# A change to a kernel

A Trainium2 kernel in raw Bass. Each change is traced through the code before it is run; then its result is given, and at the end why.

## The inputs

From the reference program:

~~~python
D_MODEL = 1024
BATCH = 1
SEQ = 512
DEPTH = 2
GRID_W = 64
CTX_LEN = 256
HEAD_DIM = 64
EPS = 1e-6
HG_HEADS = 4
HG_DK = 64
HG_DV = 64
HG_WIDTH = HG_HEADS * HG_DK
HG_CHUNK = 64
SWA_HEADS = 6
SWA_KV_HEADS = 2
SWA_GROUP = SWA_HEADS // SWA_KV_HEADS
SWA_WINDOW = 128
SWA_BLOCK = 128
ROPE_BASE = 10000.0
NAT_HEADS = 6
NAT_ROWS = 8
NAT_COLS = 16
NAT_QCOLS = 16
NAT_SLAB = 32
MIX_WIDTH = HG_WIDTH + SWA_HEADS * HEAD_DIM + NAT_HEADS * HEAD_DIM
PROJ_SPLITS = (HG_WIDTH,) * 5 + (SWA_HEADS * HEAD_DIM, SWA_KV_HEADS * HEAD_DIM, SWA_KV_HEADS * HEAD_DIM) + (NAT_HEADS * HEAD_DIM,) * 3
PROJ_WIDTH = sum(PROJ_SPLITS)
PEER_HEADS = 8
PEER_NKEYS = 128
PEER_EXPERTS = PEER_NKEYS * PEER_NKEYS
PEER_DK = 256
PEER_TOPK = 16
PEER_BLOCK = 128
kernel_name = "hybrid_hgrn2_swa_natten_peer_dit"
_drawn_inputs = setup_inputs
def setup_inputs(seed: int = 0) -> dict:
    key = jax.random.key(seed)
    ks = jax.random.split(key, 19)
    D = D_MODEL
    def n(k, shape, s):
        return jax.random.normal(k, shape, jnp.float32) * s
    return {
        "x": n(ks[0], (BATCH, SEQ, D), 1.0),
        "c": n(ks[1], (BATCH, D), 1.0),
        "ctx": n(ks[2], (BATCH, CTX_LEN, D), 1.0),
        "c_ctx": n(ks[3], (D,), 1.0),
        "w_mod": n(ks[4], (DEPTH, D, 6 * D), 0.5 * D ** -0.5),
        "b_mod": n(ks[5], (DEPTH, 6 * D), 0.01),
        "norm_mix_w": 1.0 + n(ks[6], (DEPTH, D), 0.02),
        "norm_ffn_w": 1.0 + n(ks[7], (DEPTH, D), 0.02),
        "w_in": n(ks[8], (DEPTH, D, PROJ_WIDTH), D ** -0.5),
        "hgrn_lb_logits": n(ks[9], (2, DEPTH, HG_WIDTH), 0.5),
        "hgrn_norm_w": 1.0 + n(ks[10], (DEPTH, HG_WIDTH), 0.02),
        "swa_sink": n(ks[11], (DEPTH, SWA_HEADS), 1.0),
        "nat_rpb": n(ks[12], (DEPTH, NAT_HEADS, 2 * NAT_ROWS - 1, 2 * NAT_COLS - 1), 0.5),
        "w_out": n(ks[13], (DEPTH, MIX_WIDTH, D), MIX_WIDTH ** -0.5),
        "peer_wq": n(ks[14], (DEPTH, D, PEER_HEADS * PEER_DK), D ** -0.5),
        "peer_subkeys": n(ks[15], (DEPTH, PEER_HEADS, 2, PEER_NKEYS, PEER_DK // 2), (PEER_DK // 2) ** -0.5),
        "peer_u": n(ks[16], (DEPTH, PEER_EXPERTS, D), D ** -0.5),
        "peer_v": n(ks[17], (DEPTH, PEER_EXPERTS, D), 0.5),
        "final_norm_w": 1.0 + n(ks[18], (D,), 0.02),
    }
def setup_inputs(seed=0):
    import zlib
    import numpy as np
    out = dict(_drawn_inputs(seed))
    spreads = {}
    factors = {'b_mod': 3.154,
     'norm_mix_w': 6.19,
     'norm_ffn_w': 12.89,
     'hgrn_lb_logits': 6.305,
     'hgrn_norm_w': 7.176,
     'swa_sink': 8.0,
     'nat_rpb': 3.878,
     'final_norm_w': 8.366}
    for name, (base, spread) in spreads.items():
        noise = np.random.default_rng([zlib.crc32(name.encode()), seed]).standard_normal(out[name].shape)
        drawn = base * np.exp(spread * noise) if base else spread * noise
        out[name] = __import__('jax').numpy.asarray(drawn.astype(out[name].dtype))
    for name, factor in factors.items():
        out[name] = (out[name] * factor).astype(out[name].dtype)
    return out
~~~

## The kernel

This version passes the check below. Parts that the changes do not touch are left out, as marked.

~~~python
import numpy as np
import concourse.bass as bass
from concourse import mybir
from contextlib import ExitStack
D = 1024
P = 128
KD = D // P
CTX, SEQ, DEPTH = 256, 512, 2
TOK = CTX + SEQ
NB = TOK // P
CB = CTX // P
GRID_W, GRID_H = 64, SEQ // 64
# ... lines 13 to 16 left out
TW = 256
# ... lines 18 to 20 left out
PASS = 2 * P
LEVELS = 7
# ... lines 23 to 61 left out
        at, due = 0.0, []
# ... lines 63 to 71 left out
    buf, prev, last = [], [], {}
# ... lines 73 to 78 left out
        last[j] = r
# ... lines 80 to 87 left out
def build(nc, d, out):
    with ExitStack() as ctx:
        def sb(name, shape, dt=F32):
            return ctx.enter_context(nc.sbuf_tensor(name, shape, dt))
        def sem(name):
            return ctx.enter_context(nc.semaphore(name))
# ... lines 94 to 100 left out
        small = sb("small", [P, 160])
# ... lines 102 to 111 left out
        h_high = nc.alloc_sbuf_tensor_at("h_high", [P, KD, TOK], F32R, offset=at_arena)
        h_low = nc.alloc_sbuf_tensor_at("h_low", [P, KD, TOK], F32R, offset=at_split)
        w_high = nc.alloc_sbuf_tensor_at("w_high", [P, HALVES, HALF_K, TW], F32R, offset=at_split + 4 * KD * TOK)
# ... lines 115 to 117 left out
        def view(start, *dims):
            size = int(np.prod(dims))
            assert start + size <= ARENA
            names = "abcde"[:len(dims)]
            spec = " ".join(names)
            flat = arena[:, start:start + size]
            if len(dims) == 1:
                return flat
            return flat.rearrange(f"p ({spec}) -> p {spec}", **dict(zip(names, dims)))
        bT = small[:, 0:64].rearrange("p (n s) -> p n s", s=2)
        nw = small[:, 64:64 + 16].rearrange("p (n k) -> p n k", n=2)
        ss = small[:, 130:136]
        rs = small[:, 136:142]
        lbx = small[:, 84:92].rearrange("p (d q l) -> p d q l", d=2, q=2)
        lbc = small[:, 92:100].rearrange("p (d q v) -> p d q v", d=2, q=2)
        lbt = small[:, 100:108].rearrange("p (d q l) -> p d q l", d=2, q=2)
        sink = small[:, 108:114]
        nm = small[:, 114:118]
        rsum = small[:, 118:122]
        esink = small[:, 146:150]
        rden = small[:, 150:154]
        lbst = small[:, 122:126].rearrange("p (d v) -> p d v", d=2)
        mxs = small[:, 126:130]
        den = small[:, 154:158]
        c0 = small[:, 130:146].rearrange("p (k s) -> p k s", s=2)
        hT = view(24576, KD, TOK)
        mix = view(6144, NB, D)
        hgF = view(12288, 6, TOK)
        hvg = view(16896, NB, 512)
        W = 19968
        z_s, q_s, k_s, lf_s, t_s = (view(W + i * TOK, TOK) for i in range(5))
# ... lines 149 to 163 stand in the diff
        rr = view(W + 3072, NB, 4)
        CST = ARENA - 1344
        masks = arena[:, CST:CST + 512].bitcast(U8).rearrange("p (d l t) -> p d l t", d=2, l=LEVELS + 1)
        cosT = view(CST + 512, 4, 32)
        sinT = view(CST + 640, 4, 32)
        swam = view(CST + 768, 2, P)
        natm = view(CST + 1024, GRID_W)
        hnw = view(CST + 1088, 256)
        Q12 = 12288
        q12 = view(Q12, 12 * TOK)
        k8 = view(21504, 8 * TOK)
# ... lines 175 to 178 left out
        qst = view(30720, TOK)
        Pm = [view(i * TOK, TOK) for i in range(2)]
        PT = [view((2 + i) * TOK, TOK) for i in range(2)]
        biast = [view(4 * TOK + i * 512, 512) for i in range(2)]
        mixT = view(0, KD, TOK)
# ... lines 184 to 189 left out
        def late_at(l, m):
            each = LATE[l] // 4
            dr = m // each % 2
            return slice(32 * dr, 32 * dr + 2), 6144 + m // (2 * each) * 2 * D + late_col(m % each)
# ... lines 194 to 218 left out
        GD = 4
# ... lines 220 to 262 left out
        FIRST_GATES = 7
# ... lines 264 to 282 left out
        pcol = small[:, 80:82]
        pint = small[:, 82:84].bitcast(U32)
        hx = [nc.dram_tensor(f"hx{i}", (PK * P * PASS, 1), F32).ap() for i in range(2)]
# ... lines 286 to 288 left out
        PS = [ctx.enter_context(nc.psum_tensor(f"PS{i}", [P, 1024], F32)) for i in range(4)]
        bank = [PS[i // 2][:, 512 * (i % 2):512 * (i % 2) + 512] for i in range(8)]
        s = {n: sem(n) for n in (
# ... lines 292 to 294 left out
            "proj_done", "ev_act", "ev_dve", "hg_absz", "hg_lsig", "hg_mix", "hg_mixed", "hg_karg", "hg_k",
            "hg_qarg", "hg_qexp", "hg_qk", "lv_diff", "lv_exp", "lv_ops", "lv_pe", "lv_used", "st_diff", "lv_first",
            "st_exp", "st_ops", "st_tr", "st_kht", "st_u", "st_hist", "st_out", "st_saved", "ro_ms", "ro_r",
# ... lines 298 to 322 left out
        def lv_halves(ap3, lv):
            H = 1 << lv
            v = ap3.rearrange("p c (b h) -> p c b h", h=2 * H)
            return v[:, :, :, 0:H], v[:, :, :, H:2 * H]
        def chunks3(ap):
            return ap.rearrange("p (c t) -> p c t", t=P)
        @block.sync
        def _(sp):
            tally = {"tiles": 0}
            def stream(src, count, width=TILE_F, dense=None):
                base = tally["tiles"]
# ... lines 334 to 354 left out
                tally["tiles"] += count
            def tiles(src, first, end):
                for j in range(first, end):
                    n = tally["tiles"]
                    if n >= SLOTS:
                        sp.wait_ge(s["slot_free"], n - SLOTS + 1)
                    sp.dma_start(ring[:, n % SLOTS, :], src[j]).then_inc(w_ready[n % SLOTS], 16)
                    tally["tiles"] += 1
            def products(l, f):
                base, q = tally["tiles"], tally.setdefault("products", 0)
# ... lines 365 to 400 left out
                tally["tiles"] += PK + WQ_TILES
# ... lines 402 to 420 left out
        def _(pool):
            t = {}
            end = staged(pool, t)
            def const(dst, src):
                pool.dma_start(dst, src).then_inc(s["consts_in"], 16)
# ... lines 426 to 435 left out
            for l in range(DEPTH):
# ... lines 437 to 439 left out
                for dst, src in ((bT, d["bT"][l]), (nw, d["nw"][l]),
# ... lines 441 to 444 left out
                    pool.dma_start(dst, src).then_inc(s["layer_in"], 16)
# ... lines 446 to 458 left out
                nb = NB - fb
                incl, excl = Bx[:, :, 1:P + 1], Bx[:, :, 0:P]
                for pr in range(2):
                    for dr in range(2):
                        def n_(per_dir, k):
                            return pr * (2 * per_dir) + (4 * l + dr) * per_dir + k
                        pool.wait_ge(s["hg_qk"], n_(1, 1))
                        for lv in range(1, LEVELS):
                            H = 1 << lv
                            if lv >= 2:
                                pool.wait_ge(s["lv_ops"], n_(LEVELS, lv - 1))
# ... lines 470 to 474 left out
                            pool.tensor_tensor(drt, ir if dr == 0 else after_, ref, ALU.subtract).then_inc(s["lv_diff"], 1)
# ... lines 476 to 485 left out
                def bias(h, qb, wait_value):
# ... lines 487 to 520 left out
                def take_activations(n, b, ks):
                    src, at = hx[(b - f0) // 2], eA[:, b % 2]
# ... lines 523 to 615 left out
                for r, (b, k) in enumerate(order):
# ... lines 617 to 621 left out
                    while homes and r >= due[homes[0][0] + 6]:
                        c, dst, src = homes.pop(0)
                        pool.wait_ge(s["gfull"], dn * PK + c)
                        pool.dma_start(dst, src).then_inc(s["gate_in"], 16)
# ... lines 626 to 636 left out
                if l + 1 < DEPTH:
                    for dst, b in ([(xrX[:, b - f0, :], b) for b in settled_inside(l)] + [(xr[:, i, :], b0 + i) for i in range(2)]
# ... lines 639 to 641 left out
                        pool.dma_start(d["xs"][b * P:(b + 1) * P, :], dst).then_inc(s["x_stored"], 16)
# ... lines 643 to 686 left out
        def halves_behind(its, at_item):
            own = [i for i, it in enumerate(its) if it[1] == its[at_item][1]]
# ... lines 689 to 691 left out
        def evacuate(op, item, ps):
            kind, tl, part = item
            if kind == "tok":
                b = part
                dst = (hvg[:, b, (tl - 3) * TW:(tl - 2) * TW] if tl < 5 else
# ... lines 697 to 704 left out
            for e in range(2):
                if ft < 3:
                    base = (6 + 2 * ft + e) * TOK
                    dst = q12[0:64, base + at:base + end_]
                else:
                    base = (2 + 2 * (ft - 3) + e) * TOK
                    dst = k8[0:64, base + at:base + end_]
# ... lines 712 to 714 left out
        def _(pe):
            t = {"tiles": 0, "items": 0}
# ... lines 717 to 720 left out
                pe.wait_ge(w_ready[sl], i * 16 + 16 * (t["tiles"] // SLOTS + 1))
            def turn_keys(l, b):
# ... lines 723 to 729 left out
                src = sqk[:, b, :] if b < CB else rqs[b % 2]
                for m in range(0 if b >= first_block(l) else 3, 4):
                    mm = pe.transpose(bank[6 + b % 2][:, m * P:(m + 1) * P], src[:, m * P:(m + 1) * P], ident[:, :])
# ... lines 733 to 741 left out
                    g = t["tiles"]
# ... lines 743 to 775 left out
                        t["tiles"] += 1
# ... lines 777 to 793 left out
            def attention(l, first, staged_before):
                us = flow(l)
                def scores(i):
# ... lines 797 to 803 left out
                    at = (head // 3) * TOK if kind == "swa" else (2 + head) * TOK
                    for c, t0, n in pieces(kind, j):
                        mm = pe.matmul(PS[i % 2][:, c:c + n], qst[:, (j + 2) * P:(j + 3) * P],
                                       k8[:, at + t0:at + t0 + n], start=True, stop=True)
                    mm.then_inc(s["scores_done"], 1)
                def trans(i):
# ... lines 810 to 813 left out
                    for c in range(width(kind, j) // P):
                        mm = pe.transpose(PS[2][:, c * P:(c + 1) * P], Pm[i % 2][:, c * P:(c + 1) * P], ident[:, :])
# ... lines 816 to 837 left out
            for l in range(DEPTH):
                fb = first_block(l)
                if l == 0:
                    pe.wait_ge(s["silu_done"], 1)
                    for n in range(FIRST):
                        pe.wait_ge(w_ready[n % SLOTS], 16 * (n // SLOTS + 1))
                        for k in range(KD):
                            mm = pe.matmul(PS[n // 4][0:2, (n % 4) * TW:(n % 4 + 1) * TW], sT[:, k, :],
                                           slot(n % SLOTS)[:, k, :], start=(k == 0), stop=(k == KD - 1))
                        mm.then_inc(s["slot_free"], 1)
                    t["tiles"] += FIRST
# ... lines 849 to 860 left out
                for pr in range(2):
                    for dr in range(2):
                        def n_(per_dir, k):
                            return pr * (2 * per_dir) + (4 * l + dr) * per_dir + k
                        def late_tile(j):
                            m = dr * each + j
                            g = t["tiles"] + m
                            pe.wait_ge(s["late_taken"], pr * (2 * each) + (l * LATE[0] + m + 1))
                            pe.wait_ge(w_ready[g % SLOTS], pr * (each // 2 * 16) + 16 * (g // SLOTS + 1))
# ... lines 870 to 873 left out
                            pe.wait_ge(s["late_done"], pr * (2 * each) + (l * LATE[0] + m + 1))
# ... lines 875 to 877 left out
                        pe.wait_ge(s["hg_qk"], n_(1, 1))
                        pe.wait_ge(s["hg_k"], n_(1, 1))
                        if n_(1, 0):
                            pe.wait_ge(s["st_saved"], n_(1, 0))
                        for e in range(2):
                            for c in range(fb, NB):
                                mm = pe.matmul(PS[1 + e][:, c * P:(c + 1) * P], k_s[64 * e:64 * e + 64, c * P:(c + 1) * P],
                                               q_s[64 * e:64 * e + 64, c * P:(c + 1) * P], start=True, stop=True)
                        mm.then_inc(s["lv_pe"], 1)
                        for lv in range(LEVELS):
# ... lines 888 to 896 stand in the diff
                        late_tile(each - 2)
# ... lines 898 to 904 stand in the diff
                        for c in range(NB):
                            mm = pe.transpose(PS[0][:, c * P:(c + 1) * P], Kh[:, c * P:(c + 1) * P], ident[:, :])
                        mm.then_inc(s["st_tr"], 1)
                        pe.wait_ge(s["st_kht"], n_(1, 1))
                        for c in range(NB):
                            mm = pe.matmul(PS[1][:, c * P:(c + 1) * P], KhT[:, c * P:(c + 1) * P],
                                           hvg[:, c, pr * P:pr * P + P], start=True, stop=True)
                        mm.then_inc(s["st_u"], 1)
                        late_tile(each - 1)
                        pe.wait_ge(s["st_hist"], n_(1, 1))
                        order = [0, 1, 2, 3, 4, 5] if dr == 0 else [1, 0, 5, 4, 3, 2]
# ... lines 916 to 924 left out
                t["tiles"] += LATE[l]
# ... lines 926 to 968 left out
                t["tiles"] += 4
# ... lines 970 to 988 left out
                        g = t["tiles"] + j
# ... lines 990 to 1014 left out
                        t["tiles"] += WQ_TILES
# ... lines 1016 to 1054 left out
                    t["tiles"] = base + meet * SLOTS
# ... lines 1056 to 1067 left out
                    t["tiles"] = base + PK + WQ_TILES
# ... lines 1069 to 1098 left out
                        pe.wait_ge(w_ready[sl], i * 16 + 16 * (t["tiles"] // SLOTS + 1))
# ... lines 1100 to 1144 left out
                    t["tiles"] += PK
# ... lines 1146 to 1148 left out
        def _(act):
# ... lines 1150 to 1152 left out
            def norm_scales(blocks, src, bufs, settled=None):
                base = t.get("norm", 0)
                n = len(blocks)
                for j, i in enumerate(settled or range(n)):
# ... lines 1157 to 1160 left out
                    act.activation(bufs[j % 2], src[:, i, :], ACT.Square, accum_out=ss[:, i:i + 1]
# ... lines 1162 to 1164 left out
                link(act.activation(rs[:, 0:n], ss[:, 0:n], ACT.Ln))
                act.activation(rs[:, 0:n], rs[:, 0:n], ACT.Exp, scale=-0.5).then_inc(s["rms_ready"], 1)
            def norm_columns(blocks, nidx, dst):
                base = t.get("norm", 0)
                for i, b in enumerate(blocks):
                    st = 1 if b < CB else 0
                    act.wait_ge(s["xT_done"], base + i + 1)
                    for k in range(4):
                        last = act.activation(dst[:, k, i * P:(i + 1) * P], bank[2 * ((base + i) % 2)][:, k * P:(k + 1) * P], ACT.Identity,
                                              scale=modA[:, nidx, k, st:st + 1], bias=modp[:, nidx * 16 + k, st:st + 1])
                    last.then_inc(s["hT_act"], 1)
                t["norm"] = base + len(blocks)
            def norm(blocks, src, nidx, bufs, dst):
                norm_scales(blocks, src, bufs)
                norm_columns(blocks, nidx, dst)
# ... lines 1180 to 1184 left out
                g, j = tile_at(t["tiles"], l, tl), half_at(l, tl) + half
# ... lines 1186 to 1191 left out
            def turned_keys(l, b):
                q12v = q12.rearrange("p (h t) -> p h t", t=TOK)
                k8v = k8.rearrange("p (h t) -> p h t", t=TOK)
                ps4 = bank[6 + b % 2].rearrange("p (m t) -> p m t", t=P)
                act.wait_ge(s["rope_T"], NB * l + b + 1)
                ts = slice(b * P, (b + 1) * P)
# ... lines 1198 to 1217 left out
            def attention(l, first):
                us = flow(l)
                def exps(i):
# ... lines 1221 to 1226 left out
                    if kind == "swa":
                        act.activation(esink[:, i % 4:i % 4 + 1], sink[:, head:head + 1], ACT.Exp, bias=nm[:, i % 4:i % 4 + 1])
                    act.activation(Pm[i % 2][:, 0:w], PS[i % 2][:, 0:w], ACT.Exp, bias=nm[:, i % 4:i % 4 + 1],
                                   accum_out=rsum[:, i % 4:i % 4 + 1]).then_inc(s["exp_done"], 1)
                def evac(i):
# ... lines 1232 to 1235 left out
                    act.activation(PT[i % 2][:, 0:w], PS[2][:, 0:w], ACT.Copy).then_inc(s["pt_ready"], 1)
# ... lines 1237 to 1245 left out
            act.activation(sT[:, :, :], sT[:, :, :], ACT.Exp).then_inc(s["set_a"], 1)
            act.activation(lbt, lbx, ACT.Exp).then_inc(s["set_a"], 1)
            act.wait_ge(s["set_v"], 3)
            act.activation(lbt[:, :, :, 1:2], lbt[:, :, :, 0:1], ACT.Ln).then_inc(s["set_a"], 1)
            for l in range(DEPTH):
# ... lines 1251 to 1258 left out
                    norm_scales(every, xk, xn, settled_inside(l - 1) + [NB - 2, NB - 1] + beside_dense(l - 1)[-1:])
                norm_columns(every, 0, hT)
                end(f"norm{l}")
                for i in range(0, KD, 2):
                    act.activation(h_high[:, i:i + 2, :], hT[:, i:i + 2, :], ACT.Copy).then_inc(s["h_hi"], 1)
                for half in range(2):
                    high_of_tile(l, 1, half)
# ... lines 1266 to 1283 stand in the diff
                            act.wait_ge(s["hg_mix"], pr * 2 + (dr + 1))
                            link(act.activation(t_s, t_s, ACT.Exp))
                            act.activation(t_s, t_s, ACT.Ln, bias=1.0).then_inc(s["hg_mixed"], 1)
                        def take_late(j):
                            m = dr * (LATE[l] // 4) + j
                            act.wait_ge(s["late_done"], pr * (LATE[l] // 2) + (l * LATE[0] + m + 1))
                            at = 6144 + late_col(j)
                            act.activation(arena[32 * dr:32 * dr + 2, pr * (2 * D) + at:pr * (2 * D) + at + TW],
# ... lines 1292 to 1295 left out
                        for lv in range(LEVELS):
                            if lv:
                                act.wait_ge(s["lv_diff"], n_(LEVELS - 1, lv))
                            else:
                                act.wait_ge(s["lv_first"], n_(1, 1))
                            act.activation(Dl[lv % 2][:, own], Dl[lv % 2][:, own], ACT.Exp).then_inc(s["lv_exp"], 1)
                            if each == 6 and lv in (3, 5):
                                take_late(2 + lv // 2 - 1)
                        act.wait_ge(s["st_diff"], n_(1, 1))
                        incl, excl = Bx[:, :, 1:P + 1], Bx[:, :, 0:P]
                        if dr == 0:
                            act.activation(chunks3(Qh)[:, fb:], incl[:, fb:], ACT.Exp)
                            act.activation(Kh, Dl[0], ACT.Exp)
                        else:
                            act.activation(chunks3(Kh), excl, ACT.Exp)
                            act.activation(Qh[:, own], Dl[0][:, own], ACT.Exp)
                        act.activation(Fd, Bx[:, :, P:P + 1].rearrange("p c o -> p (c o)"), ACT.Exp
# ... lines 1313 to 1318 stand in the diff
                for half in range(2):
                    high_of_tile(l, 5, half)
                act.wait_ge(s["ro_ms"], l + 1)
                link(act.activation(rr[:, fb:, :], rr[:, fb:, :], ACT.Ln))
                act.activation(rr[:, fb:, :], rr[:, fb:, :], ACT.Exp, scale=-0.5).then_inc(s["ro_r"], 1)
                act.wait_ge(s["ro_garg"], l + 1)
                link(act.activation(gT[:, fb:, :], gT[:, fb:, :], ACT.Exp))
                link(act.activation(gT[:, fb:, :], gT[:, fb:, :], ACT.Ln, bias=1.0))
                act.activation(gT[:, fb:, :], gT[:, fb:, :], ACT.Exp, scale=-1.0).then_inc(s["ro_g"], 1)
# ... lines 1328 to 1342 left out
                t["tiles"] += (FIRST if l == 0 else 0) + LATE[l] + IN_TILES + OUT_TILES
# ... lines 1344 to 1355 left out
                def gates():
                    ps_ = t.get("pass", 0)
                    for tb in range(2):
                        act.wait_ge(s["gexp"], 2 * ps_ + tb + 1)
                        act.activation(bss[tb], bss[tb], ACT.Exp).then_inc(s["gready"], 1)
# ... lines 1361 to 1369 left out
                        t["tiles"] += WQ_TILES
# ... lines 1371 to 1436 left out
                    t["tiles"] += PK + WQ_TILES
                    t["products"] = t.get("products", 0) + 1
                    end(f"up{l}{f}")
                for b0 in (NB - 2,):
                    ps_ = t.get("dense", 0)
                    gb = ps_ * (PASS // 4)
                    def weigh_group(i, g):
# ... lines 1444 to 1446 left out
                        for q in range(4):
                            at = arena[:, bass.ds(i * (4 * GD) + (KT0 + 2 * PASS + 4 * g + q), 1)]
                            last = act.activation(oneA[g][:, q, :], oneR[g][:, q, :].bitcast(F32), ACT.Identity, scale=at)
# ... lines 1450 to 1470 left out
                    t0 = t["tiles"]
# ... lines 1472 to 1500 left out
                    t["tiles"] += PK
# ... lines 1502 to 1509 left out
            act.activation(rs[:, 0:4], rs[:, 0:4], ACT.Exp, scale=-0.5).then_inc(s["rms_ready"], 1)
        @block.vector
        def _(dve):
# ... lines 1513 to 1520 left out
            def norm_rows(i, src, bufs):
# ... lines 1522 to 1525 left out
                dve.tensor_scalar(bufs[i % 2], src[:, i, :], rs[:, i:i + 1], None, ALU.mult).then_inc(s["xn_ready"], 1)
# ... lines 1527 to 1550 left out
                g, j = tile_at(t["tiles"], l, tl), half_at(l, tl) + half
# ... lines 1552 to 1573 left out
            def attention(l, first, nat_n):
# ... lines 1575 to 1596 left out
                def post(i):
                    (kind, head, j), c = us[i], slice(i % 4, i % 4 + 1)
                    dve.wait_ge(s["exp_done"], first + (i + 1))
                    if kind == "swa":
                        link(dve.tensor_tensor(den[:, c], rsum[:, c], esink[:, c], ALU.add))
                        link(dve.reciprocal(rden[:, c], den[:, c]))
                        col, own = head * 64 + 256, 64 * (head // 3)
                    else:
                        link(dve.reciprocal(rden[:, c], rsum[:, c]))
                        col, own = head * 64 + 256 + 384, 64
# ... lines 1607 to 1618 left out
            def head_lists(h, count):
# ... lines 1620 to 1641 left out
                for col, i0, na, nb_ in GROUPS:
                    full = [P, 2, na, nb_]
                    last = dve.tensor_tensor(cand[:, h % 2, :, col:col + na * nb_].rearrange("p t (a b) -> p t a b", a=na),
                                             tva[:, :, 2 * h, i0:i0 + na].unsqueeze(3).broadcast_to(full),
                                             tva[:, :, 2 * h + 1, 0:nb_].unsqueeze(2).broadcast_to(full), ALU.add)
# ... lines 1647 to 1710 left out
            def lookups():
                full = [P, HALF, TOPK, TOPK]
                each = [(hf, tb, v) for hf in range(2) for tb in range(2) for v in range(2)]
                for hf, tb, v in each:
                    at = (pafs, pbfs)[v][tb][:, HALF * hf:HALF * (hf + 1)]
                    last = dve.tensor_tensor(eqs[hf][tb][v], at.unsqueeze(3).broadcast_to(full),
                                             iota[:, 0:TOPK].unsqueeze(1).unsqueeze(1).broadcast_to(full), ALU.is_equal)
# ... lines 1718 to 1720 left out
                for hf, tb, v in each:
                    tfh = tifs[tb].rearrange("p (h o) k -> p h o k", o=2)[:, HALF * hf:HALF * (hf + 1), v, :]
                    last = dve.tensor_tensor(eqs[hf][tb][v], eqs[hf][tb][v], tfh.unsqueeze(2).broadcast_to(full), ALU.mult)
# ... lines 1724 to 1729 left out
            def retrieve(ps_, stored, pause):
# ... lines 1731 to 1738 left out
                for tb in range(2):
                    dve.tensor_tensor(bss[tb], bss[tb], gsums[tb].unsqueeze(2).broadcast_to(wide), ALU.subtract
# ... lines 1741 to 1755 left out
                for tb in range(2):
                    dve.tensor_tensor(by_head(tb, 2), bss[tb], gsums[tb].unsqueeze(2).broadcast_to(wide), ALU.mult
# ... lines 1758 to 1765 left out
            dve.tensor_tensor(lbx, lbx, lbt[:, :, :, 0:1].broadcast_to([P, 2, 2, 2]), ALU.subtract
# ... lines 1767 to 1775 left out
            for l in range(DEPTH):
                fb = first_block(l)
                nb = NB - fb
                def modulate(n, at, runs, b, w):
                    for src, k0, k1 in runs:
                        last = dve.tensor_tensor(modp[:, n * 16 + k0:n * 16 + k1, :],
                                                 bank[src][:, at + 2 * k0:at + 2 * k1].rearrange("p (n s) -> p n s", s=2),
# ... lines 1783 to 1785 left out
                    link(dve.tensor_tensor(modA[:, n, :, :], modA[:, n, :, :], w.unsqueeze(2).broadcast_to([P, KD, 2]),
                                           ALU.mult))
                if l == 0:
                    dve.wait_ge(s["layer_in"], 128)
                    for r in range(2):
                        dve.wait_ge(s["slot_free"], 4 * r + 4)
                        dve.tensor_copy(rows[0:2, r * D:(r + 1) * D], PS[r][0:2, :]).then_inc(s["row_taken"], 1)
# ... lines 1793 to 1802 left out
                    dve.wait_ge(s["h_hi"], t["split"])
                    dve.tensor_tensor(h_low[:, i:i + 2, :], hT[:, i:i + 2, :], h_high[:, i:i + 2, :].bitcast(F32),
                                      ALU.subtract).then_inc(s["h_lo"], 1)
                for half in range(2):
                    low_of_tile(l, 1, half)
                project(l, range(0, 5))
                end(f"projA{l}")
# ... lines 1810 to 1816 stand in the diff
                def save(pr, way):
                    count = 4 * l + 2 * pr + way + 1
                    dve.wait_ge(s["st_out"], count)
                    for e in range(2):
                        dst = mix[:, fb:, pr * P + 64 * e:pr * P + 64 * e + 64]
                        src = bank[4 + e][:, fb * 64:NB * 64].rearrange("p (c d) -> p c d", d=64)
                        if way == 0:
                            last = dve.tensor_copy(dst, src)
                        else:
# ... lines 1826 to 1842 stand in the diff
                        dve.wait_ge(s["hg_lsig"], n_(1, 1))
                        link(dve.scalar_tensor_tensor(out=lf_s, in0=z_s, scalar=0.0, in1=t_s, op0=ALU.min,
                                                      op1=ALU.subtract))
                        dve.tensor_tensor(k_s, lf_s, z_s, ALU.subtract).then_inc(s["hg_karg"], 1)
                        if l:
                            lb, lm = lbst[:, dr, 0:1], lbst[:, dr, 1:2]
                            link(dve.tensor_scalar(lf_s, lf_s, lm, None, ALU.add))
                            link(dve.tensor_scalar(z_s, lf_s, lb, None, ALU.subtract))
                            dve.scalar_tensor_tensor(out=t_s, in0=z_s, scalar=-1.0, in1=z_s, op0=ALU.mult,
                                                     op1=ALU.min).then_inc(s["hg_mix"], 1)
                            dve.wait_ge(s["hg_mixed"], pr * 2 + (dr + 1))
                            link(dve.scalar_tensor_tensor(out=lf_s, in0=lf_s, scalar=lb, in1=t_s, op0=ALU.max,
                                                          op1=ALU.add))
                        if dr:
# ... lines 1857 to 1863 stand in the diff
                                                          ALU.mult, ALU.add)
                        last.then_inc(s["hg_qk"], 1)
                        dve.wait_ge(s["hg_qk"], n_(1, 1))
                        incl, excl = Bx[:, :, 1:P + 1], Bx[:, :, 0:P]
                        def diff_first():
                            dl, drt = lv_halves(chunks3(Dl[0])[:, fb:], 0)
                            il, ir = lv_halves(incl[:, fb:], 0)
                            xl, xr = lv_halves(excl[:, fb:], 0)
                            dve.tensor_tensor(dl, xr, il if dr == 0 else xl, ALU.subtract)
                            dve.tensor_tensor(drt, ir if dr == 0 else xr, xr, ALU.subtract).then_inc(s["lv_first"], 1)
                        def ops(lv):
                            dve.wait_ge(s["lv_exp"], n_(LEVELS, lv + 1))
                            if lv >= 2:
                                dve.wait_ge(s["lv_pe"], n_(LEVELS + 1, lv))
                            if lv == 0:
# ... lines 1879 to 1889 stand in the diff
                            dve.wait_ge(s["lv_pe"], n_(LEVELS + 1, lv + 2))
# ... lines 1891 to 1908 stand in the diff
                            ops(lv)
                            merge(lv - 1)
                        dve.wait_ge(s["lv_ops"], n_(LEVELS, LEVELS))
                        dve.tensor_tensor(chunks3(Dl[0]), Bx[:, :, P:P + 1].broadcast_to([P, NB, P]),
                                          incl if dr == 0 else excl, ALU.subtract).then_inc(s["st_diff"], 1)
                        merge(LEVELS - 1)
                        dve.wait_ge(s["st_exp"], n_(1, 1))
# ... lines 1916 to 1921 stand in the diff
                        link(dve.tensor_copy(Ub[64:128, :, :], u[64:128, :, 64:128]))
                        order = [0, 1, 2, 3, 4, 5] if dr == 0 else [1, 0, 5, 4, 3, 2]
                        for n in range(NB - 1):
                            c = order[n]
                            op = dve.scalar_tensor_tensor(out=Sh[:, n + 1, :], in0=Sh[:, n, :], scalar=Fd[:, c:c + 1],
                                                          in1=Ub[:, c, :], op0=ALU.mult, op1=ALU.add)
                            if n < NB - 2:
# ... lines 1929 to 1943 left out
                def readout(l, fb, nb, ho, gt, gin, modulate):
# ... lines 1945 to 1947 left out
                    link(dve.tensor_tensor(gt, gt, hnw.unsqueeze(1).broadcast_to([P, nb, 256]), ALU.mult))
                    yield 0
                    dve.wait_ge(s["ro_r"], l + 1)
                    for c in range(fb, NB):
                        h4 = mix[:, c, 0:256].rearrange("p (h d) -> p h d", d=64)
                        last = dve.tensor_tensor(h4, h4, rr[:, c, :].unsqueeze(2).broadcast_to([P, 4, 64]), ALU.mult)
# ... lines 1954 to 1969 left out
                def rotated(l):
# ... lines 1971 to 1975 left out
                    for j in range(4):
# ... lines 1977 to 1986 left out
                        cs, sn = (tt[:, j, :].rearrange("p (f i) -> p f i", f=2).unsqueeze(1).broadcast_to([P, 8, 2, 16])
# ... lines 1988 to 2001 left out
                project(l, range(5, 12), readout(l, fb, nb, ho, gt, gin, modulate))
                t["tiles"] += (FIRST if l == 0 else 0) + LATE[l] + IN_TILES + OUT_TILES
# ... lines 2004 to 2011 left out
                t["mixb"] = mb + nb
                t["gate"] = t.get("gate", 0) + 2 + nb
# ... lines 2014 to 2019 left out
                for i, b in enumerate(range(fb, NB)):
# ... lines 2021 to 2024 left out
                    for tl in range(OUT_TILES):
                        n = base + i * OUT_TILES + tl
                        st = 1 if b < CB else 0
                        cols = slice(tl * TW, (tl + 1) * TW)
# ... lines 2029 to 2038 left out
                t["y"] = base + OUT_TILES * nb
                t["norm"] = t.get("norm", 0) + 2
                t["stored"] = t.get("stored", 0) + nb
# ... lines 2042 to 2054 left out
                def weigh(n, q, loads):
# ... lines 2056 to 2058 left out
                    part = slice(32 * q, 32 * q + 32)
                    link(dve.tensor_tensor(aX[n][:, part], aX[n][:, part], gX[n][:, part], ALU.mult))
                def add_row(n, y, row, j, k):
# ... lines 2062 to 2066 left out
                    total = PS[1][:, :]
# ... lines 2068 to 2082 left out
                for f in gathered_passes(l):
# ... lines 2084 to 2110 left out
                    if not second:
                        own = retrieve(t["pass"], 0, 4 * FIRST_GATES + 1)
                        while next(own) >= 0:
                            pass
                        t["tiles"] += WQ_TILES
# ... lines 2116 to 2158 left out
                    t["tiles"] += PK + WQ_TILES
                    end(f"up{l}{f}")
                for b0 in (NB - 2,):
                    ps_ = t.get("dense", 0)
                    gb = ps_ * (PASS // 4)
                    def one_hots(i, first):
                        for g in range(GD):
# ... lines 2166 to 2171 left out
                            if g % 2:
                                dve.tensor_tensor(oneB[g], iota[:, :].unsqueeze(1).broadcast_to([P, 4, P]),
                                                  at[:, 1].unsqueeze(2).broadcast_to([P, 4, P]), ALU.is_equal)
                                for n in range(4):
                                    own, gate = (arena[:, bass.ds(i * (4 * GD) + (KT0 + v * PASS + 4 * g + n), 1)]
# ... lines 2177 to 2239 left out
                    t["tiles"] += PK
# ... lines 2241 to 2260 left out
def shape_tables():
# ... lines 2262 to 2265 left out
    masks = np.zeros((P, 2, LEVELS + 1, P), np.uint8)
    for lv in range(LEVELS):
        H = 1 << lv
        same = (s_ // (2 * H)) == (t_ // (2 * H))
# ... lines 2270 to 2335 left out
~~~

## The check

Each version is built for the chip and then run in the instruction-level simulator with its race detector on. The run must end, and the outputs must be finite and agree with the reference within bounds. A version can fail by a data race, a semaphore race, a deadlock, NaN or inf, wrong values, a read of memory that it has not written, or a refusal by the build. The simulator fills memory that was never written with NaN and refuses most reads of bytes that still belong to an earlier tile.

## Change 1, to the kernel above

~~~diff
--- before.py
+++ after.py
@@ -149,15 +149,15 @@
         Bx = view(W + 5 * TOK, NB, P + 1)
         W2 = W + 5 * TOK + NB * (P + 1)
         Dl = [view(W2 + i * TOK, TOK) for i in range(2)]
-        Qt = [view(W2 + (2 + i) * TOK, TOK) for i in range(2)]
+        Qt = [view(W2 + (2 + i) * TOK, NB * 64) for i in range(2)]
         Kt = [view(W2 + (4 + i) * TOK, TOK) for i in range(2)]
-        Asc = view(W2 + 6 * TOK, 2, NB, P)
+        Asc = view(W2 + 6 * TOK, NB, 2, P)
         Qh, Kh, KhT = (view(W2 + (8 + i) * TOK, TOK) for i in range(3))
         Ub = view(W2 + 11 * TOK, NB, 64)
         Sh = view(W2 + 11 * TOK + NB * 64, NB, 64)
         Fd = view(W2 + 12 * TOK, NB)
         ones = t_s[:, 0:P]
-        sig = KhT
+        sig = Dl[1]
         xin = view(12288, NB, D)
         gS = view(W, NB, 256)
         gT = view(W + 1536, NB, 256)
@@ -888,9 +888,12 @@
                             pe.wait_ge(s["lv_ops"], n_(LEVELS, lv + 1))
                             if lv >= 1:
                                 pe.wait_ge(s["lv_used"], n_(LEVELS + 1, max(1, lv - 1)))
-                            for c in range(fb, NB):
-                                mm = pe.matmul(PS[lv % 3][:, c * P:(c + 1) * P], Kt[lv % 2][:, c * P:(c + 1) * P],
-                                               Qt[lv % 2][:, c * P:(c + 1) * P], start=True, stop=True)
+                            for e in range(2):
+                                own = slice(64 * e, 64 * e + 64)
+                                for c in range(fb, NB):
+                                    mm = pe.matmul(PS[lv % 3][:, c * P + 64 * e:c * P + 64 * e + 64],
+                                                   Kt[lv % 2][own, c * P:(c + 1) * P], Qt[lv % 2][own, c * 64:(c + 1) * 64],
+                                                   start=True, stop=True)
                             mm.then_inc(s["lv_pe"], 1)
                             if each == 6 and lv in (1, 3):
                                 late_tile(2 + lv // 2)
@@ -898,7 +901,7 @@
                         pe.wait_ge(s["lv_used"], n_(LEVELS + 1, LEVELS + 1))
                         for e in range(2):
                             for c in range(fb, NB):
-                                pe.matmul(bank[4 + e][:, c * 64:c * 64 + 64], Asc[:, e, c, :],
+                                pe.matmul(bank[4 + e][:, c * 64:c * 64 + 64], Asc[:, c, e, :],
                                           hvg[:, c, pr * P + 64 * e:pr * P + 64 * e + 64],
                                           start=(c == fb), stop=False, skip_group_check=True)
                         pe.wait_ge(s["st_ops"], n_(1, 1))
@@ -1266,18 +1269,20 @@
                 project(l, range(0, 5))
                 end(f"projA{l}")
                 own = slice(fb * P, TOK)
+                def open_direction(pr, dr):
+                    if dr == 0:
+                        act.wait_ge(s["hg_qarg"], pr + (2 * l + 1))
+                        link(act.activation(sig[:, own], sig[:, own], ACT.Exp))
+                        link(act.activation(sig[:, own], sig[:, own], ACT.Ln, bias=1.0))
+                        act.activation(sig[:, own], sig[:, own], ACT.Exp, scale=-1.0).then_inc(s["hg_qexp"], 1)
+                    act.wait_ge(s["hg_absz"], 4 * l + 2 * pr + dr + 1)
+                    link(act.activation(t_s, t_s, ACT.Exp))
+                    act.activation(t_s, t_s, ACT.Ln, bias=1.0).then_inc(s["hg_lsig"], 1)
+                open_direction(0, 0)
                 for pr in range(2):
                     for dr in range(2):
                         def n_(per_dir, k):
                             return pr * (2 * per_dir) + (4 * l + dr) * per_dir + k
-                        if dr == 0:
-                            act.wait_ge(s["hg_qarg"], pr + (2 * l + 1))
-                            link(act.activation(sig[:, own], sig[:, own], ACT.Exp))
-                            link(act.activation(sig[:, own], sig[:, own], ACT.Ln, bias=1.0))
-                            act.activation(sig[:, own], sig[:, own], ACT.Exp, scale=-1.0).then_inc(s["hg_qexp"], 1)
-                        act.wait_ge(s["hg_absz"], n_(1, 1))
-                        link(act.activation(t_s, t_s, ACT.Exp))
-                        act.activation(t_s, t_s, ACT.Ln, bias=1.0).then_inc(s["hg_lsig"], 1)
                         act.wait_ge(s["hg_karg"], n_(1, 1))
                         act.activation(k_s, k_s, ACT.Exp, bias=lbst[:, dr, 1:2] if l else 0.0).then_inc(s["hg_k"], 1)
                         if l:
@@ -1313,6 +1318,8 @@
                                        ).then_inc(s["st_exp"], 1)
                         act.wait_ge(s["st_tr"], n_(1, 1))
                         act.activation(KhT, PS[0][:, 0:TOK], ACT.Copy).then_inc(s["st_kht"], 1)
+                        if (pr, dr) != (1, 1):
+                            open_direction(pr + dr, 1 - dr)
                         take_late(each - 2)
                         take_late(each - 1)
                 end(f"hg{l}")
@@ -1810,7 +1817,6 @@
                 dve.wait_ge(s["layer_in"], 128 * (l + 1))
                 dve.memset(Bx[:, :, 0:1], 0.0)
                 for i in range(2):
-                    dve.memset(Qt[i], 0.0)
                     last = dve.memset(Kt[i], 0.0)
                 link(last)
                 at0 = fb * P
@@ -1826,17 +1832,19 @@
                             last = dve.tensor_tensor(dst, src, dst, ALU.add)
                     last.then_inc(s["st_saved"], 1)
                     dve.wait_ge(s["st_saved"], count)
+                def open_direction(pr, dr):
+                    if dr == 0:
+                        link(dve.tensor_copy(q_s[:, at0:], hgF[:, pr, at0:]))
+                        dve.tensor_scalar(sig[:, at0:], q_s[:, at0:], -1.0, 80.0, ALU.mult, ALU.min).then_inc(s["hg_qarg"], 1)
+                    dve.tensor_copy(lbst[:, dr, :], small[:, pr * 2 + (92 + 4 * dr):pr * 2 + (94 + 4 * dr)])
+                    link(dve.tensor_copy(z_s, hgF[:, 2 + 2 * dr + pr, :]))
+                    dve.scalar_tensor_tensor(out=t_s, in0=z_s, scalar=-1.0, in1=z_s, op0=ALU.mult, op1=ALU.min
+                                             ).then_inc(s["hg_absz"], 1)
+                open_direction(0, 0)
                 for pr in range(2):
                     for dr in range(2):
                         def n_(per_dir, k):
                             return pr * (2 * per_dir) + (4 * l + dr) * per_dir + k
-                        if dr == 0:
-                            link(dve.tensor_copy(q_s[:, at0:], hgF[:, pr, at0:]))
-                            dve.tensor_scalar(sig[:, at0:], q_s[:, at0:], -1.0, 80.0, ALU.mult, ALU.min).then_inc(s["hg_qarg"], 1)
-                        dve.tensor_copy(lbst[:, dr, :], small[:, pr * 2 + (92 + 4 * dr):pr * 2 + (94 + 4 * dr)])
-                        link(dve.tensor_copy(z_s, hgF[:, 2 + 2 * dr + pr, :]))
-                        dve.scalar_tensor_tensor(out=t_s, in0=z_s, scalar=-1.0, in1=z_s, op0=ALU.mult, op1=ALU.min
-                                                 ).then_inc(s["hg_absz"], 1)
                         if dr == 0:
                             dve.wait_ge(s["hg_qexp"], pr + (2 * l + 1))
                             link(dve.tensor_tensor(q_s[:, at0:], q_s[:, at0:], sig[:, at0:], ALU.mult))
@@ -1857,7 +1865,7 @@
                             save(pr, 0)
                         elif pr:
                             save(0, 1)
-                        dve.memset(Asc[:, :, fb:], 0.0)
+                        dve.memset(Asc[:, fb:], 0.0)
                         link(dve.memset(ones, 1.0))
                         for c in range(NB):
                             last = dve.tensor_tensor_scan(Bx[:, c, 1:P + 1], ones, lf_s[:, c * P:(c + 1) * P], 0.0,
@@ -1879,11 +1887,8 @@
                                 dve.wait_ge(s["hg_k"], n_(1, 1))
                             qs, ks = (1, 0) if dr == 0 else (0, 1)
                             E = lv_halves(chunks3(Dl[lv % 2])[:, fb:], lv)
-                            qh = Qt[lv % 2].rearrange("p (c e b h) -> p c e b h", c=NB, e=2, h=1 << lv)[:, fb:]
-                            ql = lv_halves(chunks3(q_s)[:, fb:], lv)[qs]
-                            for e in range(2):
-                                own = slice(64 * e, 64 * e + 64)
-                                dve.tensor_tensor(qh[own, :, e], E[qs][own], ql[own], ALU.mult)
+                            qh = Qt[lv % 2].rearrange("p (c b h) -> p c b h", c=NB, h=1 << lv)[:, fb:]
+                            dve.tensor_tensor(qh, E[qs], lv_halves(chunks3(q_s)[:, fb:], lv)[qs], ALU.mult)
                             dve.tensor_tensor(lv_halves(chunks3(Kt[lv % 2])[:, fb:], lv)[ks], E[ks],
                                               lv_halves(chunks3(k_s)[:, fb:], lv)[ks], ALU.mult).then_inc(s["lv_ops"], 1)
                         def merge(lv):
@@ -1891,18 +1896,16 @@
                             if lv >= 0:
                                 dve.wait_ge(s["lv_used"], n_(LEVELS + 1, lv + 1))
                             dve.memset(small[:, 159:160], 0.0)
-                            for e in range(2):
-                                if lv >= 0:
-                                    dst = lv_halves(Asc[:, e, fb:], lv)[1 - dr]
-                                    mk = lv_halves(masks[:, dr, lv:lv + 1, :], lv)[1 - dr].broadcast_to(
-                                        [P, nb, P >> (lv + 1), 1 << lv])
-                                    src = PS[lv % 3][:, 0:TOK].rearrange(
-                                        "p (c e b h) -> p c e b h", c=NB, e=2, h=1 << lv)[:, fb:, e]
-                                else:
-                                    dst = Asc[:, e, fb:]
-                                    mk = masks[:, dr, LEVELS, :].unsqueeze(1).broadcast_to([P, nb, P])
-                                    src = chunks3(PS[1 + e][:, 0:TOK])[:, fb:]
-                                last = dve.copy_predicated(dst, mk, src)
+                            if lv >= 0:
+                                both = Asc[:, fb:].rearrange("p c e t -> p (c e) t")
+                                mk = lv_halves(masks[:, dr, lv:lv + 1, :], lv)[1 - dr].broadcast_to(
+                                    [P, 2 * nb, P >> (lv + 1), 1 << lv])
+                                src = PS[lv % 3][:, fb * P:TOK].rearrange("p (x b h) -> p x b h", x=2 * nb, h=1 << lv)
+                                last = dve.copy_predicated(lv_halves(both, lv)[1 - dr], mk, src)
+                            else:
+                                mk = masks[:, dr, LEVELS, :].unsqueeze(1).broadcast_to([P, nb, P])
+                                for e in range(2):
+                                    last = dve.copy_predicated(Asc[:, fb:, e], mk, chunks3(PS[1 + e][:, 0:TOK])[:, fb:])
                             last.then_inc(s["lv_used"], 1)
                         diff_first()
                         for lv in range(LEVELS):
@@ -1916,6 +1919,8 @@
                         dve.tensor_tensor(Qh[:, at0:], Qh[:, at0:], q_s[:, at0:], ALU.mult)
                         dve.tensor_tensor(Kh, Kh, k_s, ALU.mult).then_inc(s["st_ops"], 1)
                         dve.memset(Sh[:, 0, :], 0.0)
+                        if (pr, dr) != (1, 1):
+                            open_direction(pr + dr, 1 - dr)
                         dve.wait_ge(s["st_u"], n_(1, 1))
                         u = chunks3(PS[1][:, 0:TOK])
                         dve.tensor_copy(Ub[0:64, :, :], u[0:64, :, 0:64])
~~~

### Trace

1. Diff in order.
 - Views: `Qt` shrinks to NB*64 columns. `Asc` becomes (NB, 2, P). `sig` moves from `KhT` to `Dl[1]`.
 - PE levels: two K=64 matmuls per block replace one K=128 matmul, into `PS[lv % 3]`. The `Asc` operand index changes.
 - ACT: the head of a direction becomes `open_direction`, called once before the loops and then after `st_kht`.
 - DVE: the `Qt` memset goes. `open_direction` is called before the loops and after `st_ops`. The `Asc` memset slice changes. `ops` writes `Qt` in one instruction. `merge` is fused over e.

2. Addresses. W = 19968, so `Bx` starts at 23808 and W2 = 23808 + 774 = 24582. `Dl[0]` is 24582..25350, `Dl[1]` 25350..26118, `Qt[0]` 26118..26502, `Qt[1]` 26886..27270, `Kt` starts at 27654, and `KhT` is at 32262. Nothing grows. `Asc` keeps 1536 columns.

3. Does the first `sig` write hit live `hT` (24576..30720)? DVE waits `h_hi` and reads `hT` into `h_low` before `project(l, range(0, 5))`. The `Kt` memset, inside that same range, follows before `open_direction(0, 0)`. The last printed reads of `hT` on DVE are therefore ahead of the write, with the `link` wait on the `Kt` memset between them, and ACT's reads are covered by `h_hi`.

4. `Qt` without its memset: at level lv, `rearrange("p (c b h) ...", c=NB, h=1 << lv)` gives b = 64/H. At lv 0 that is 64×1, at lv 3 8×8, at lv 6 1×64. `E[qs]` and the q half both have shape [P, nb, 64/H, H]. All 64 columns of each c >= fb are written on all 128 partitions. PE reads `Qt[own, c*64:(c+1)*64]` for c >= fb only, so no unwritten byte is read.

5. Level arithmetic. Formerly `Qt` held q on partitions 0..63 in the e=0 columns and on 64..127 in the e=1 columns, with zeros elsewhere, and a K=128 product gave columns c*128+64e. Now `Kt[own]` times `Qt[own]` contracts 64 partitions into `c * P + 64 * e`. The sums are the same. Both operands start at partition 0 or 64 together, M=128 and N=64.

6. PSUM flags: each product is a single matmul with start=True. Clearing the bank's written bits does not erase its neighbours' data, and nothing adds to them afterwards. With c=3, e=1, the columns are 448..511, inside the first bank. With c=4, e=0, they are 512..575, in the second. No output crosses a bank.

7. Could row tiles 0 and 64 collide in one bank? The Trainium skill's PSUM page says TensorE writes from different row tiles into one bank × quadrant can collide. The loop puts e outside: e=0 runs c=fb..5 and ends with c=4,5 in the second bank, then e=1 begins at c=fb in the first. When e=1 reaches c=4, at least two e=1 matmuls lie behind it, even for fb=2. Adjacent instructions at the change of row tile therefore use different banks. The skill also says matmuls start and complete in program order. No adjacent same-bank pair exists, but the spacing is not a semaphore, so a small risk remains.

8. Reuse waits of `Qt` and `Kt`: `ops(lv)` for lv>=2 waits `lv_pe` at `n_(LEVELS + 1, lv)`. PE's initial increment plus levels 0..lv-2 makes exactly lv. One increment still follows both e loops, so it covers all blocks. At lv=2 the value 2 means level 0 is finished with `Qt[0]`.

9. `merge` for lv>=0: `Asc[:, fb:]` has strides 256 for c and 128 for e, so (c e) merges to stride 128. Halves are [P, 2nb, P>>(lv+1), H]. The source from fb*P to TOK has nb*128 = 2nb*64 elements, with x = 2(c-fb)+e, matching PE's c*128+64e. For fb=2, nb=4, x=3 reads columns 448..511, which is c=3, e=1, and the destination is `Asc` c=3, e=1. The mask broadcast is equal over x. At lv=6 the shapes are [P, 2nb, 1, 64]. There are three free dimensions, one PSUM input, and the destination in SBUF.

10. `merge(-1)` writes `Asc[:, fb:, e]`, shape [P, nb, P], from `PS[1 + e]`, as its mask shape requires. The memset `Asc[:, fb:]` covers both e. PE reads `Asc[:, c, e, :]` for c >= fb, after `lv_used` at `LEVELS + 1`. The layouts agree.

11. Early opening: arguments (pr+dr, 1-dr) run (0,0)→(0,1), (0,1)→(1,0), (1,0)→(1,1), and stop at (1,1). `hg_absz` is waited at 4l+2pr+dr+1, equal to the old n_(1,1). `hg_qarg` is waited at 2l+1 and 2l+2. `hg_absz` has one increment per opening, `hg_qarg` one per opening with `dr` 0.

12. Does the early write of `sig` hit a live `Dl[1]`? The last use is level 5: Pool writes it, ACT applies Exp, and DVE `ops(5)` reads it, all before `st_ops` on DVE. `st_diff` and the last Exp use `Dl[0]`. The next Pool write, lv=1, waits `hg_qk` of the new direction. DVE increments that after waiting `hg_qexp` and reading `sig`. Staying in `KhT` would have met PE's `st_u` read; the move avoids it.

13. `q_s` is overwritten after (0,1). Its PE reader is finished, by the `lv_pe` waits. The DVE read into `Qh` is earlier in the same in-order queue. `k_s` and `lf_s` are not touched. `t_s`, including `ones`, was last read by the scans, and `z_s` by the gate arithmetic, both earlier on DVE. `lbst` gets the other dr's column, whose ACT reader ended at an earlier `hg_k`.

14. Read-after-write inside the opening: `link` stands on the `q_s` and `z_s` copies before they are read. ACT's chains keep their `link` calls and start from `hg_qarg` or `hg_absz`. ACT's results return through `hg_qexp` and `hg_lsig`, which the loop body still waits on.

15. Can it lock? DVE opens after incrementing `st_ops` and waits for nothing from ACT before `st_u`. PE needs `st_kht`, which ACT increments before opening. ACT then waits `hg_absz`, which DVE issues without needing PE. The `take_late` calls follow, so the copying out of PE's last two late tiles is only delayed. No cycle forms.

16. Lines 1929 to 1943 and 916 to 924 are left out. No printed line there uses `z_s`, `t_s` or `sig`, and the verdict does not rest on them.

17. Forecast: a pass. The riskiest new access is the early `sig` write into `Dl[1]`, closed by Pool's wait `pool.wait_ge(s["hg_qk"], n_(1, 1))` and DVE's own earlier `ops(5)`. Second is the row-tile sharing of `PS[lv % 3]`, softened by the outer e loop.

Verdict before the run: it passes the check (chance of passing: 82 in 100).

### Result

The version failed with a data race.

~~~text
PsumBankConflict: PSUM bank conflict (core 0): PE WRITE(PS0) and the earlier PE WRITE(PS0) both use PSUM bank 0, partitions 0-31, and nothing orders them: the earlier instruction is PE instruction #672 and engine PE is only synchronized with PE instructions through #656. PSUM collision: two Tensor Engine matmuls from different row tiles (stationary operands at SBUF partitions 0 and 64, tiling mode 64x128) write the same PSUM bank quadrant (partitions 0-127 and 0-127) without ordering. The PE array runs different row tiles of one tiling mode concurrently; on trn2 this is NRT error 1004 (PSUM_COLLISION) at 4 or more fp32 columns per matmul and silently wrong sums at 1-2 columns.
Prior Instruction I-7753 :  PE Matmult out=[dt.float32@PS0_set+384:[[1024, 128], [1, 64]]] in=[dt.float32@arena_set+26310:[[35264, 64], [1, 64]], dt.float32@arena_set+28038:[[35264, 64], [1, 128]]] start_tensor_calc=True stop_tensor_calc=True tile_size=(64, 128) tile_position=(0, 0) 
Current Instruction I-7756 :  PE Matmult out=[dt.float32@PS0_set+64:[[1024, 128], [1, 64]]] in=[dt.float32@arena_set+2283014:[[35264, 64], [1, 64]], dt.float32@arena_set+2284550:[[35264, 64], [1, 128]]] start_tensor_calc=True stop_tensor_calc=True tile_size=(64, 128) tile_position=(64, 0) 
~~~

## Trying a fix

The message pairs I-7753, row tile 0, output `PS0_set+384` (c=3, e=0), with I-7756, row tile 64, output `PS0_set+64` (c=0, e=1). Both lie in bank 0, and PE is synchronized only through #656, before #672. The new `c * P + 64 * e` output columns put both halves in every bank of `PS[lv % 3]`. The two matmuls between them, c=4 and c=5, order nothing, so the spacing argument of step 7 fails. Each row tile needs its own bank. Half e=0 can end at column 512 and e=1 begin there: column 128+64x with x = c+e*nb. With `Asc` blocks numbered by the same x, both sides keep one stride and `merge` stays fused; a separate offset of 512*e would need a fourth free dimension.

~~~diff
--- before.py
+++ after.py
@@ -152,5 +152,5 @@
         Qt = [view(W2 + (2 + i) * TOK, NB * 64) for i in range(2)]
         Kt = [view(W2 + (4 + i) * TOK, TOK) for i in range(2)]
-        Asc = view(W2 + 6 * TOK, NB, 2, P)
+        Asc = view(W2 + 6 * TOK, 2 * NB, P)
         Qh, Kh, KhT = (view(W2 + (8 + i) * TOK, TOK) for i in range(3))
         Ub = view(W2 + 11 * TOK, NB, 64)
@@ -892,5 +892,6 @@
                                 own = slice(64 * e, 64 * e + 64)
                                 for c in range(fb, NB):
-                                    mm = pe.matmul(PS[lv % 3][:, c * P + 64 * e:c * P + 64 * e + 64],
+                                    x = c + e * (NB - fb)
+                                    mm = pe.matmul(PS[lv % 3][:, 128 + 64 * x:192 + 64 * x],
                                                    Kt[lv % 2][own, c * P:(c + 1) * P], Qt[lv % 2][own, c * 64:(c + 1) * 64],
                                                    start=True, stop=True)
@@ -902,5 +903,5 @@
                         for e in range(2):
                             for c in range(fb, NB):
-                                pe.matmul(bank[4 + e][:, c * 64:c * 64 + 64], Asc[:, c, e, :],
+                                pe.matmul(bank[4 + e][:, c * 64:c * 64 + 64], Asc[:, c + e * (NB - fb), :],
                                           hvg[:, c, pr * P + 64 * e:pr * P + 64 * e + 64],
                                           start=(c == fb), stop=False, skip_group_check=True)
@@ -1866,5 +1867,5 @@
                         elif pr:
                             save(0, 1)
-                        dve.memset(Asc[:, fb:], 0.0)
+                        dve.memset(Asc[:, fb:NB + nb], 0.0)
                         link(dve.memset(ones, 1.0))
                         for c in range(NB):
@@ -1898,13 +1899,15 @@
                             dve.memset(small[:, 159:160], 0.0)
                             if lv >= 0:
-                                both = Asc[:, fb:].rearrange("p c e t -> p (c e) t")
+                                both = Asc[:, fb:NB + nb]
                                 mk = lv_halves(masks[:, dr, lv:lv + 1, :], lv)[1 - dr].broadcast_to(
                                     [P, 2 * nb, P >> (lv + 1), 1 << lv])
-                                src = PS[lv % 3][:, fb * P:TOK].rearrange("p (x b h) -> p x b h", x=2 * nb, h=1 << lv)
+                                src = PS[lv % 3][:, 128 + 64 * fb:128 + 64 * (NB + nb)].rearrange(
+                                    "p (x b h) -> p x b h", x=2 * nb, h=1 << lv)
                                 last = dve.copy_predicated(lv_halves(both, lv)[1 - dr], mk, src)
                             else:
                                 mk = masks[:, dr, LEVELS, :].unsqueeze(1).broadcast_to([P, nb, P])
                                 for e in range(2):
-                                    last = dve.copy_predicated(Asc[:, fb:, e], mk, chunks3(PS[1 + e][:, 0:TOK])[:, fb:])
+                                    last = dve.copy_predicated(Asc[:, fb + e * nb:NB + e * nb], mk,
+                                                               chunks3(PS[1 + e][:, 0:TOK])[:, fb:])
                             last.then_inc(s["lv_used"], 1)
                         diff_first()
~~~

Row tile 0 now ends at column 512 and row tile 64 starts there, so no bank receives both within a level. The initial `PS[1 + e]` products are separated from levels 1 and 2 by `lv_used`. For fb=0 the outputs end at column 896 of 1024, and `Asc` still holds 1536 columns. No count changes. The remaining risk is a fault in the early opening that this conflict hid; the traced waits make a pass the likelier outcome. Chance of passing: 85 in 100.

The patched version failed with a data race.

~~~text
RaceCondition: Single-core race (core 0)
WRITE(arena) without proper synchronization with prior op READ(arena) which is DVE instruction #183, but this WRITE is only synchronized with DVE instructions through #180.
Prior Instruction I-21660 : DVE TensorTensor wait:S[st_exp]>=2 out=[dt.float32@arena_set+30726:[[35264, 128], [1, 768]]] in=[dt.float32@arena_set+30726:[[35264, 128], [1, 768]], dt.float32@arena_set+20736:[[35264, 128], [1, 768]]] op=AluOpType.mult 
Current Instruction I-21663 : DVE TensorCopy out=[dt.float32@arena_set+20736:[[35264, 128], [1, 768]]] in=[dt.float32@arena_set+13056:[[35264, 128], [1, 768]]]  update:S[dve_chain]++1
~~~

### A second try, on top of the first

The first try's cause and patch held: the bank conflict is gone, and a fault that it hid shows. I-21663 is the opening's copy from `hgF` into `q_s` at 20736 (19968+768). I-21660, DVE #183, is the `Qh` product that reads the same `q_s`. DVE is synchronized only through #180, so trace step 13 trusted an in-order queue where a completion wait is needed. The call `open_direction(pr + dr, 1 - dr)` placed after `st_ops` brings the two together. The `Kh` product after #183 increments `st_ops`; DVE must wait for that count before opening. Waiting inside the copy's branch would serve equally, but before the call the direction's own `n_(1, 1)` is at hand. The opening's other targets, `z_s`, `t_s`, `sig` and `lbst`, were last read before waits that DVE has already passed.

~~~diff
--- before.py
+++ after.py
@@ -1924,4 +1924,5 @@
                         dve.memset(Sh[:, 0, :], 0.0)
                         if (pr, dr) != (1, 1):
+                            dve.wait_ge(s["st_ops"], n_(1, 1))
                             open_direction(pr + dr, 1 - dr)
                         dve.wait_ge(s["st_u"], n_(1, 1))
~~~

`st_ops` at `n_(1, 1)` covers the `Kh` product and, in DVE's queue order, the `Qh` product before it, so `q_s` is free when the copy starts. DVE itself issues that increment after `st_exp`, so the wait adds no cycle and changes no count. The opening still precedes the wait for `st_u`. What remains is a third hidden conflict in the second layer or in a left-out reader, which is less likely than a pass. Chance of passing: 86 in 100.

The patched version passed the check.

The run confirms both repairs together, in the simulator and not on a chip. They cure the faults and keep the merged `copy_predicated`. The `st_ops` wait also precedes the two openings with `dr` 1, which never write `q_s`; inside `if dr == 0` it would order less. "Each row tile needs its own bank" is too strong, since a wait between the e loops would also serve. "would need a fourth free dimension" is too strong: `Asc` padded to 8 blocks per half gives one stride, if the gap blocks are taken too and views are moved to make room, for at fb=0 that range takes 14 blocks, 1792 columns, where 1536 stand before `Qh`.

## Why change 1 failed

The rule that decides the first fault is in the message and in the Trainium skill's PSUM page: writes from different row tiles of one tiling mode to one bank and quadrant need explicit synchronization; queue order does not count. Before the change each level used one product over all 128 partitions per block, hence one row tile.

The second fault is a write after a read on one engine: the check refused the overwrite of `q_s` because no semaphore that DVE had waited for showed the `Qh` product complete, and its place in the same queue was not enough. Before the change the `q_s` copy stood behind `dve.wait_ge(s["st_u"], n_(1, 1))`. PE waits `st_ops` before the transposes and raises `st_u` only later, so that wait covered the `Qh` product. Moving the opening in front of it removed the cover.

The skill page reports error 1004 on trn2 at 4 or more columns; these matmuls have 64. A chip is therefore exposed to the bank conflict, though this exact pair, with two matmuls between, was not run there.

The trace in hindsight. Step 7 found the right place and the right rule, then dismissed it: "No adjacent same-bank pair exists, but the spacing is not a semaphore, so a small risk remains." It let two intervening matmuls and program-order completion stand in for synchronization, although the same skill page leaves ordering between row tiles to software.

Step 6 checked the written bits and that no output crosses a bank, not which row tiles share it. The first product of a direction already used two row tiles, but into `PS[1 + e]`, separate banks; that was the pattern to compare with.

Step 13 made the second error. It closed DVE's own read of `q_s` with "earlier in the same in-order queue", and the second run refused exactly that. Its closing of PE's read by the `lv_pe` waits drew no message. Step 14 checked the opening for reads after writes only; the same question was due for writes after reads, against the waits left behind by the move.

Step 17 ranked the row-tile sharing second, called it softened by the outer e loop, and did not list `q_s`. The arithmetic of steps 2, 4 and 9 holds. The patched version keeps the early opening, with one wait in front of it.

To carry over. When a full-height matmul is split into products whose stationary operands start at different partitions, list the PSUM bank of every output per row tile; any quadrant of a bank shared by two row tiles of one tiling mode needs a wait or an explicit drain between the writes, however many matmuls lie between. When code moves ahead of a wait, find what that wait also ordered, on the same engine too: an in-order queue may not by itself close a write after a read for this check.
